# A change to a kernel

A Trainium2 kernel in Tile for eight cores. Each change is traced through the code before it is run; then its result is given, and at the end why.

## The reference

~~~python
import jax, jax.numpy as jnp
from jax import lax
import numpy as np
D_MODEL = 1024
BATCH = 1
SEQ = 1024
DEPTH = 1
D_PLE = 256
HEAD_DIM = 64
ROPE_DIM = HEAD_DIM // 4
ROPE_THETA = 500000.0
N_HEADS_A = 8
N_HEADS_B = 8
WIDTH_A = N_HEADS_A * HEAD_DIM
WIDTH_B = N_HEADS_B * HEAD_DIM
N_IDX_HEADS = 8
IDX_DIM = 64
TOPK_MAX = 256
Q_BLOCK = 128
EPS = 1e-6
NEG = -1e30
SPLITS = (WIDTH_A, HEAD_DIM, HEAD_DIM, WIDTH_A,
          N_IDX_HEADS * IDX_DIM, IDX_DIM, N_IDX_HEADS,
          WIDTH_B, WIDTH_B, WIDTH_B, N_HEADS_B, WIDTH_B)
D_IN = sum(SPLITS)
kernel_name = "hybrid_dsa_fox_gated_block"
def _offsets():
    offs, acc = [], 0
    for w in SPLITS[:-1]:
        acc += w
        offs.append(acc)
    return offs
def rmsnorm(x, g):
    xf = x.astype(jnp.float32)
    y = xf * lax.rsqrt(jnp.mean(xf * xf, axis=-1, keepdims=True) + EPS) * g.astype(jnp.float32)
    return y.astype(x.dtype)
def partial_rope(x, pos):
    half = ROPE_DIM // 2
    freqs = ROPE_THETA ** (-jnp.arange(half, dtype=jnp.float32) / half)
    ang = pos.astype(jnp.float32)[:, None] * freqs[None, :]
    cos = jnp.cos(ang)[None, :, None, :]
    sin = jnp.sin(ang)[None, :, None, :]
    x1 = x[..., :half].astype(jnp.float32)
    x2 = x[..., half:ROPE_DIM].astype(jnp.float32)
    rot = jnp.concatenate([x1 * cos - x2 * sin, x2 * cos + x1 * sin], axis=-1).astype(x.dtype)
    return jnp.concatenate([rot, x[..., ROPE_DIM:]], axis=-1)
def to_blocks(t):
    B, S = t.shape[:2]
    t = t.reshape((B, S // Q_BLOCK, Q_BLOCK) + t.shape[2:])
    return jnp.moveaxis(t, 1, 0)
def from_blocks(t):
    t = jnp.moveaxis(t, 0, 1)
    return t.reshape((t.shape[0], t.shape[1] * t.shape[2]) + t.shape[3:])
def dsa_branch(qa, ka, va, qi, ki, wi):
    B, S = ka.shape[:2]
    topk = min(TOPK_MAX, S // 4)
    nb = S // Q_BLOCK
    key_pos = jnp.arange(S)
    scale = HEAD_DIM ** -0.5
    def block(args):
        blk, q_blk, qi_blk, wi_blk = args
        q_pos = blk * Q_BLOCK + jnp.arange(Q_BLOCK)
        causal = key_pos[None, :] <= q_pos[:, None]
        dots = jnp.einsum('bqhd,bsd->bqhs', qi_blk, ki)
        score = jnp.einsum('bqhs,bqh->bqs', jax.nn.relu(dots).astype(jnp.float32),
                           wi_blk.astype(jnp.float32))
        score = jnp.where(causal[None], score, -jnp.inf)
        _, sel = lax.top_k(score, topk)
        k_sel = jax.vmap(lambda k, i: k[i])(ka, sel)
        v_sel = jax.vmap(lambda v, i: v[i])(va, sel)
        logits = jnp.einsum('bqhd,bqkd->bhqk', q_blk, k_sel).astype(jnp.float32) * scale
        valid = sel <= q_pos[None, :, None]
        logits = jnp.where(valid[:, None], logits, NEG)
        probs = jax.nn.softmax(logits, axis=-1).astype(v_sel.dtype)
        return jnp.einsum('bhqk,bqkd->bqhd', probs, v_sel)
    out = lax.map(block, (jnp.arange(nb), to_blocks(qa), to_blocks(qi), to_blocks(wi)))
    return from_blocks(out)
def fox_branch(qb, kb, vb, log_f):
    B, S = qb.shape[:2]
    nb = S // Q_BLOCK
    key_pos = jnp.arange(S)
    scale = HEAD_DIM ** -0.5
    c = jnp.cumsum(log_f, axis=1)
    c_k = jnp.transpose(c, (0, 2, 1))
    def block(args):
        blk, q_blk, cq_blk = args
        q_pos = blk * Q_BLOCK + jnp.arange(Q_BLOCK)
        causal = key_pos[None, :] <= q_pos[:, None]
        logits = jnp.einsum('bqhd,bshd->bhqs', q_blk, kb).astype(jnp.float32) * scale
        logits = logits + jnp.transpose(cq_blk, (0, 2, 1))[..., None] - c_k[:, :, None, :]
        logits = jnp.where(causal[None, None], logits, NEG)
        probs = jax.nn.softmax(logits, axis=-1).astype(vb.dtype)
        return jnp.einsum('bhqs,bshd->bqhd', probs, vb)
    out = lax.map(block, (jnp.arange(nb), to_blocks(qb), to_blocks(c)))
    return from_blocks(out)
def setup_float32(seed: int = 0) -> dict:
    key = jax.random.key(0)
    ks = jax.random.split(key, 14)
    f32 = jnp.float32
    nrm = lambda k, shape, fan_in: jax.random.normal(k, shape, f32) * (fan_in ** -0.5)
    x = jax.random.normal(ks[0], (BATCH, SEQ, D_MODEL), f32)
    p = jax.random.normal(ks[1], (DEPTH, BATCH, SEQ, D_PLE), f32)
    w_in = nrm(ks[2], (DEPTH, D_MODEL, D_IN), D_MODEL)
    b_forget = jax.random.uniform(ks[3], (DEPTH, N_HEADS_B), f32, 1.0, 5.0)
    w_branch_a = nrm(ks[4], (DEPTH, WIDTH_A, D_MODEL), WIDTH_A)
    w_branch_b = nrm(ks[5], (DEPTH, WIDTH_B, D_MODEL), WIDTH_B)
    w_merge = nrm(ks[6], (DEPTH, D_MODEL, 2 * D_MODEL), D_MODEL)
    w_out = nrm(ks[7], (DEPTH, D_MODEL, D_MODEL), D_MODEL)
    g_pre = 1.0 + 0.02 * jax.random.normal(ks[8], (DEPTH, D_MODEL), f32)
    g_post = 1.0 + 0.02 * jax.random.normal(ks[9], (DEPTH, D_MODEL), f32)
    w_ple = nrm(ks[10], (DEPTH, D_PLE, D_MODEL), D_PLE)
    w_ple_gate = nrm(ks[11], (DEPTH, D_MODEL, D_MODEL), D_MODEL)
    g_ple = 1.0 + 0.02 * jax.random.normal(ks[12], (DEPTH, D_MODEL), f32)
    return {"x": x, "p": p, "w_in": w_in, "b_forget": b_forget,
            "w_branch_a": w_branch_a, "w_branch_b": w_branch_b, "w_merge": w_merge,
            "w_out": w_out, "g_pre": g_pre, "g_post": g_post, "w_ple": w_ple,
            "w_ple_gate": w_ple_gate, "g_ple": g_ple}
def reference_float32(x, p, w_in, b_forget, w_branch_a, w_branch_b, w_merge, w_out,
              g_pre, g_post, w_ple, w_ple_gate, g_ple):
    B, S, _ = x.shape
    pos = jnp.arange(S)
    offs = _offsets()
    idx_scale = (N_IDX_HEADS ** -0.5) * (IDX_DIM ** -0.5)
    for i in range(DEPTH):
        h = rmsnorm(x, g_pre[i])
        proj = h @ w_in[i]
        (qa, ka, va, gate_a, qi, ki, wi, qb, kb, vb, fb, gate_b) = jnp.split(proj, offs, axis=-1)
        qa = partial_rope(qa.reshape(B, S, N_HEADS_A, HEAD_DIM), pos)
        ka = partial_rope(ka.reshape(B, S, 1, HEAD_DIM), pos).reshape(B, S, HEAD_DIM)
        qi = partial_rope(qi.reshape(B, S, N_IDX_HEADS, IDX_DIM), pos)
        ki = partial_rope(ki.reshape(B, S, 1, IDX_DIM), pos).reshape(B, S, IDX_DIM)
        wi = wi * idx_scale
        att_a = dsa_branch(qa, ka, va, qi, ki, wi).reshape(B, S, WIDTH_A)
        y_a = (att_a * jax.nn.silu(gate_a)) @ w_branch_a[i]
        log_f = jax.nn.log_sigmoid(fb.astype(jnp.float32) + b_forget[i].astype(jnp.float32))
        att_b = fox_branch(qb.reshape(B, S, N_HEADS_B, HEAD_DIM),
                           kb.reshape(B, S, N_HEADS_B, HEAD_DIM),
                           vb.reshape(B, S, N_HEADS_B, HEAD_DIM), log_f).reshape(B, S, WIDTH_B)
        y_b = (att_b * jax.nn.silu(gate_b)) @ w_branch_b[i]
        m_a, m_b = jnp.split(jax.nn.sigmoid(h @ w_merge[i]), 2, axis=-1)
        out = (m_a * y_a + m_b * y_b) @ w_out[i]
        x = x + rmsnorm(out, g_post[i])
        e = p[i] @ w_ple[i]
        gate = jax.nn.sigmoid(x @ w_ple_gate[i])
        x = x + rmsnorm(gate * e, g_ple[i])
    return x
_drawn_inputs = setup_float32
def setup_float32(seed=0):
    import zlib
    import numpy as np
    out = dict(_drawn_inputs(seed))
    spreads = {}
    factors = {'g_post': 14.755, 'g_ple': 20.0}
    for name, (base, spread) in spreads.items():
        noise = np.random.default_rng([zlib.crc32(name.encode()), seed]).standard_normal(out[name].shape)
        drawn = base * np.exp(spread * noise) if base else spread * noise
        out[name] = __import__('jax').numpy.asarray(drawn.astype(out[name].dtype))
    for name, factor in factors.items():
        out[name] = (out[name] * factor).astype(out[name].dtype)
    return out
def setup_inputs():
    return {k: jnp.asarray(v).astype(jnp.bfloat16) for k, v in setup_float32(0).items()}
def reference(**inputs):
    out = reference_float32(**{k: v.astype(jnp.float32) for k, v in inputs.items()})
    return jax.tree.map(lambda v: v.astype(jnp.bfloat16), out)
~~~

## The kernel

This version passes the check below. Parts that the changes do not touch are left out, as marked.

~~~python
import numpy as np
import ml_dtypes
import concourse.bass as bass
from concourse import mybir
from concourse.dve_ops import TENSOR_TENSOR_REDUCE_ADD_MAX
BF = mybir.dt.bfloat16
F32 = mybir.dt.float32
ALU = mybir.AluOpType
ACT = mybir.ActivationFunctionType
AX = mybir.AxisListType
G8 = [list(range(8))]
NEG = -1e30
# ... lines 13 to 24 left out
def _isf(p):
    from math import erfc, sqrt
    out = np.empty_like(p)
# ... lines 28 to 37 left out
def _consts():
    c = {}
    c["ident"] = np.eye(128, dtype=ml_dtypes.bfloat16)
    q = np.arange(128)
    tri = np.where(q[None, :] <= q[:, None], 0.0, NEG).astype(ml_dtypes.bfloat16)
    c["tri"] = tri
    c["triT"] = np.ascontiguousarray(tri.T)
    j = np.arange(1920)
    c["cmask"] = np.where(j[None, :] - q[:, None] - 896 <= 0, 0.0, NEG).astype(ml_dtypes.bfloat16)
    fr = (np.float32(500000.0) ** (-np.arange(8, dtype=np.float32) / np.float32(8))).astype(np.float32)
    ang = np.arange(1024, dtype=np.float32)[:, None] * fr[None, :]
    c["rope"] = np.concatenate([np.cos(ang), np.sin(ang)], axis=1).astype(np.float32)
    c["qpos"] = np.arange(1024, dtype=np.float32)[:, None].copy()
    n = np.arange(1, 1025, dtype=np.float64)
# ... lines 52 to 63 stand in the diff
        st[:, i - 1] = 3.0 ** -i
        if i < NROUND:
            st[:, 8 + 2 * i] = -3.0 ** -i + 3.0 ** -(i + 1)
            st[:, 9 + 2 * i] = -3.0 ** -i + 2 * 3.0 ** -(i + 1)
    st[:, 8] = 1.0 / 3
    st[:, 9] = 2.0 / 3
    st[:, 24:32] = 514 + 2 * np.arange(8)
    c["steptab"] = st
    c["upper"] = (q[:, None] <= q[None, :]).astype(np.float32)
    d = np.zeros((8, 8), np.float32)
    d[np.arange(8), np.arange(8)] = 1.0
    c["delta"] = d
    return c
def kernel(tc, ins, outs):
# ... lines 78 to 80 left out
    pid = nc.sync.partition_id()
    w_in = ins["w_in"][0].rearrange("(t k) c -> k t c", k=128)
    PE, DVE = mybir.EngineType.PE, mybir.EngineType.DVE
    with tc.sbuf_pool(name="sb", bufs=1) as sb, tc.psum_pool(name="ps", bufs=2) as ps:
        T = lambda shape, dt, name, **kw: sb.tile(shape, dt, name=name, **kw)
        def mm_tile(name):
            return ps.tile([128, 1024], F32, name=name, tag="mm", bufs=2)
        def sm_tile(name):
            return ps.tile([128, 512], F32, name=name, tag="sm", bufs=2)
        def tp_tile(name):
            return ps.tile([128, 1024], BF, name=name, tag="tp", bufs=2)
        xt = T([128, 1024], BF, "xt")
        nc.sync.dma_start(xt[:], ins["x"][0])
        gpre = T([128, 1024], BF, "gpre")
# ... lines 95 to 104 stand in the diff
        rope = T([128, 16], F32, "rope")
        nc.sync.dma_start(rope[:], C["rope"][bass.ds(pid * 128, 128), :])
# ... lines 107 to 127 stand in the diff
        nc.sync.dma_start(tri[:], C["tri"][:, :])
        triT = T([128, 128], BF, "triT")
        nc.sync.dma_start(triT[:], C["triT"][:, :])
        delta = T([8, 8], F32, "delta")
        nc.sync.dma_start(delta[:], C["delta"][:, :])
        ones_f = T([128, 128], F32, "ones_f")
        nc.gpsimd.memset(ones_f[:], 1.0)
        ones_b = T([128, 1], BF, "ones_b")
        nc.gpsimd.memset(ones_b[:], 1.0)
        mhalf = T([128, 1], F32, "mhalf")
        nc.gpsimd.memset(mhalf[:], -0.5)
        phalf = T([128, 1], F32, "phalf")
        nc.gpsimd.memset(phalf[:], 0.5)
        junka = T([128, 1024], BF, "junka")
        junkv = T([128, 1024], BF, "junkv")
        def rstd_of(ssq, scale, name):
            ms = T([128, 1], F32, name + "_ms")
            nc.vector.tensor_scalar(ms[:], ssq[:], scale, 1e-6, ALU.mult, ALU.add)
            r = T([128, 1], F32, name + "_r")
            nc.gpsimd.tensor_tensor(r[:], ms[:], mhalf[:], ALU.pow)
            return r
        def transpose_rows(dst, src, n, name, eng):
            t = tp_tile(name)
            for k in range(n):
                nc.tensor.transpose(t[:, k * 128:(k + 1) * 128], src[:, k * 128:(k + 1) * 128], ident[:])
            if eng == "a":
                nc.scalar.copy(dst, t[:, 0:n * 128].rearrange("p (a b) -> p a b", b=128))
            else:
                nc.vector.tensor_copy(dst, t[:, 0:n * 128].rearrange("p (a b) -> p a b", b=128))
        def alltoall(dst, src, stream, pat="R p S f -> S p R f"):
            with tc.collective(replica_groups=G8, shared_outs=[dst], sems=1, stream=stream) as cc:
                (recv,) = cc.sems
                inc = cc.remote_dma_broadcast_einops(dst, src, remote_sem=recv, rearrange=pat)
                cc.wait_inc(recv, inc, acquire=[dst])
        def allgather(dst, src, stream, pat="R p f -> S p R f"):
            with tc.collective(replica_groups=G8, shared_outs=[dst], sems=1, stream=stream) as cc:
                (recv,) = cc.sems
                inc = cc.remote_dma_broadcast_einops(dst, src, remote_sem=recv, repeat=pat)
                cc.wait_inc(recv, inc, acquire=[dst])
        ssq = T([128, 1], F32, "ssq")
        nc.scalar.activation(junka[:], xt[:], ACT.Square, accum_out=ssq[:])
        rpre = rstd_of(ssq, 1.0 / 1024, "pre")
        y = T([128, 1024], F32, "y", tag="fA")
        nc.vector.scalar_tensor_tensor(y[:], xt[:], rpre[:], gpre[:], ALU.mult, ALU.mult)
        hi = T([128, 1024], BF, "hi", tag="s_hi")
        nc.scalar.copy(hi[:], y[:])
        lo = T([128, 1024], BF, "lo", tag="s_lo")
        nc.vector.tensor_sub(lo[:], y[:], hi[:])
        hT = T([128, 8, 128], BF, "hT", tag="s_hT")
        lT = T([128, 8, 128], BF, "lT", tag="s_lT")
        transpose_rows(hT[:], hi, 8, "tph", "v")
# ... lines 179 to 185 stand in the diff
            t = T([128, 4, nh, 8], F32, name)
            x1, x2 = qf[:, :, 0:8], qf[:, :, 8:16]
            nc.vector.tensor_tensor(t[:, 0], x1, cosb, ALU.mult)
            nc.vector.tensor_tensor(t[:, 1], x2, sinb, ALU.mult)
            nc.vector.tensor_tensor(t[:, 2], x2, cosb, ALU.mult)
            nc.vector.tensor_tensor(t[:, 3], x1, sinb, ALU.mult)
            nc.vector.tensor_tensor(x1, t[:, 0], t[:, 1], ALU.subtract)
# ... lines 193 to 204 stand in the diff
            nc.vector.tensor_scalar(wi[:], pki[:, 64:72], float(512 ** -0.5), None, ALU.mult)
            rope_apply(kif, 1, "ropek")
            kdup = T([128, 3, 2, 64], BF, "kdup")
            nc.vector.tensor_copy(kdup[:, 0], kif[:].broadcast_to([128, 2, 64]))
            nc.vector.tensor_sub(kdup[:, 1], kif[:].broadcast_to([128, 2, 64]), kdup[:, 0])
            tk = tp_tile("tk")
            for k in range(2):
                nc.tensor.transpose(tk[:, k * 128:(k + 1) * 128], kdup[:, k].rearrange("p a b -> p (a b)"), ident[:])
# ... lines 213 to 227 stand in the diff
            transpose_rows(qiT[:], qis[:].rearrange("p a b c -> p (a b c)"), 8, "tqi", "a")
            cc.wait_inc(sh, ih, acquire=[hall[:]])
            cc.wait_inc(s1, i1, acquire=[k1[:]])
            pk = mm_tile("pk")
            for k in range(8):
                nc.tensor.matmul(pk[:, 512:640], hT[:, k], wqkv[:, k, 512:640], start=(k == 0), stop=(k == 7))
            for k in range(8):
# ... lines 235 to 246 stand in the diff
            nc.vector.tensor_reduce(kp2[:, 193:194], na[:], AX.X, ALU.max)
            nc.vector.tensor_copy(kdup[:, 2], qaf[:, 8].unsqueeze(1).broadcast_to([128, 2, 64]))
            tk2 = tp_tile("tk2")
            nc.tensor.transpose(tk2[:, 0:128], kdup[:, 2].rearrange("p a b -> p (a b)"), ident[:])
            nc.vector.tensor_copy(kp2[0:64, 0:128], tk2[0:64, 0:128])
            i2 = cc.remote_dma_broadcast_einops(k2[:], kp2[:], remote_sem=s2, repeat="R p f -> S p R f")
            cc.wait_inc(s2, i2, acquire=[k2[:]])
        def late(shape, name, src):
            t = T(shape, BF, name)
            idx = (slice(0, 1),) + (0,) * (len(shape) - 2) + (slice(0, 1),)
            nc.gpsimd.tensor_copy(t[idx], k2[0:1, 0, 192:193])
            nc.sync.dma_start(t[:], src)
            return t
        wbb = late([128, 4, 1024], "wbb", ins["w_branch_b"][0].rearrange("(t k) c -> k t c", k=128))
        wba = late([128, 4, 1024], "wba", ins["w_branch_a"][0].rearrange("(t k) c -> k t c", k=128))
        pt = late([128, 256], "pt", ins["p"][0, 0])
        wple = late([128, 2, 1024], "wple", ins["w_ple"][0].rearrange("(t k) c -> k t c", k=128))
        wout = late([128, 8, 1024], "wout", ins["w_out"][0].rearrange("(t k) c -> k t c", k=128))
        gpost = late([128, 1024], "gpost", ins["g_post"][0].partition_broadcast(128))
        gple = late([128, 1024], "gple", ins["g_ple"][0].partition_broadcast(128))
        wgate = late([128, 8, 1024], "wgate", ins["w_ple_gate"][0].rearrange("(t k) c -> k t c", k=128))
# ... lines 268 to 270 left out
        for j in range(2):
            for h in range(8):
                pi = ps.tile([128, 512], F32, name="pi", tag="sm", bufs=2)
                nc.tensor.matmul(pi[:], qiT[:, h], k1[:, 4 * j:4 * j + 4, 0:128], start=True, stop=False)
                nc.tensor.matmul(pi[:], qiT[:, h], k1[:, 4 * j:4 * j + 4, 128:256], start=False, stop=True)
                rl = T([128, 512], F32, "rl", bufs=3)
                if j == 0:
                    nc.scalar.activation(rl[:], pi[:], ACT.Relu, accum_out=racc[:, h:h + 1])
                else:
                    nc.scalar.activation(rl[:], pi[:], ACT.Relu)
                dst = sc[:, j * 512:(j + 1) * 512]
                prev = cmask[:, j * 512:(j + 1) * 512] if h == 0 else dst
                nc.vector.scalar_tensor_tensor(dst, rl[:], wi[:, h:h + 1], prev, ALU.mult, ALU.add)
            if j == 0:
                am = T([128, 8], F32, "am")
                mu = T([128, 1], F32, "mu")
                nc.vector.tensor_tensor_reduce(am[:], racc[:], wi[:], 1.0, 0.0, ALU.mult, ALU.add, accum_out=mu[:])
                vq = T([128, 1], F32, "vq")
                nc.vector.tensor_tensor_reduce(rj[:], am[:], am[:], 1.0, 0.0, ALU.mult, ALU.add, accum_out=vq[:])
                sdr = T([128, 1], F32, "sdr")
                nc.gpsimd.tensor_tensor(sdr[:], vq[:], phalf[:], ALU.pow)
                lo0 = T([128, 1], F32, "lo0")
                nc.vector.scalar_tensor_tensor(lo0[:], mu[:], rowtab[:, 0:1], rowtab[:, 2:3], ALU.mult, ALU.add)
                nc.vector.scalar_tensor_tensor(lo0[:], sdr[:], rowtab[:, 1:2], lo0[:], ALU.mult, ALU.add)
                w0 = T([128, 1], F32, "w0")
                nc.vector.tensor_scalar(w0[:], sdr[:], rowtab[:, 3:4], None, ALU.mult)
# ... lines 297 to 301 left out
                nc.vector.tensor_scalar(tt[:, 0], wtab[:, 8:10], lo0[:], None, ALU.add)
        dd = T([128, 1024], F32, "dd", tag="fB")
        for i in range(NROUND):
            cs = T([128, 2], F32, "cs", bufs=2)
            nc.vector.tensor_scalar(junkv[:], sc[:], tt[:, i, 0:1], -256.0, ALU.is_lt, ALU.add, accum_out=cs[:, 0:1])
            nc.scalar.activation(junka[:], sc[:], ACT.Sign, scale=-1.0, bias=tt[:, i, 1:2], accum_out=cs[:, 1:2])
            if i in (1, 2):
                hh = slice((i - 1) * 512, i * 512)
                nc.scalar.activation(dd[:, hh], sc[:, hh], ACT.Identity, bias=nlo0[:])
            hs = T([128, 1], F32, "hs", bufs=2)
            gj = T([128, 2], F32, "gj", bufs=2)
            nc.vector.tensor_scalar(gj[:], cs[:], 512.25, 0.0, ALU.is_le, ALU.add, accum_out=hs[:])
            wb = wtab[:, i:i + 1].broadcast_to([128, 2])
            base = T([128, 2], F32, "base", bufs=2)
            if i < NROUND - 1:
                nc.gpsimd.tensor_tensor(base[:], tt[:, i, 0:1].broadcast_to([128, 2]), wtab[:, 10 + 2 * i:12 + 2 * i], ALU.add)
                nc.vector.scalar_tensor_tensor(tt[:, i + 1], wb, hs[:], base[:], ALU.mult, ALU.add)
            else:
                nc.vector.scalar_tensor_tensor(tt[:, i + 1], wb, hs[:], tt[:, i, 0:1].broadcast_to([128, 2]), ALU.mult, ALU.add)
        tm_ = tt[:, NROUND, 0:1]
        sfin = T([128, 1], F32, "sfin")
        nc.scalar.activation(junka[:], sc[:], ACT.Sign, scale=-1.0, bias=tm_, accum_out=sfin[:])
        md = T([128, 1024], F32, "md", tag="fC")
# ... lines 325 to 331 left out
        nc.vector.tensor_tensor_reduce(j8[:], oh[:], m8[:], 1.0, 0.0, ALU.mult, ALU.add, accum_out=thr[:])
        maskb = T([128, 1024], BF, "maskb")
        badt = T([128, 1], F32, "badt")
        nc.vector.scalar_tensor_tensor(badt[:], thr[:], 0.0, rowtab[:, 4:5], ALU.is_le, ALU.mult)
        nc.vector.tensor_scalar(maskb[:], dd[:], thr[:], NEG, ALU.is_lt, ALU.mult)
        qab = T([128, 8, 64], BF, "qab")
        nc.vector.tensor_scalar(qab[:], qaf[:, 0:8], 0.125, None, ALU.mult)
        qaT = T([72, 8, 128], BF, "qaT")
        nc.gpsimd.memset(qaT[64:72], 0.0)
        tqa = tp_tile("tqa")
# ... lines 342 to 350 stand in the diff
                nc.tensor.matmul(pj[:], wqk[:, k], hall[:, 4 * j:4 * j + 4, k], start=(k == 0), stop=(k == 7))
            nc.scalar.mul(qT[0:64, j * 512:(j + 1) * 512], pj[0:64], 0.125)
            nc.vector.tensor_copy(kT[0:64, j * 512:(j + 1) * 512], pj[64:128])
            sq = T([128, 512], BF, "sq", bufs=2)
            nc.scalar.activation(sq[:], pj[:], ACT.Square)
            for r in range(4):
                nc.tensor.matmul(pn[:, 4 * j + r:4 * j + r + 1], sq[:, r * 128:(r + 1) * 128], ones_b[:], start=True, stop=True)
# ... lines 358 to 412 stand in the diff
        cf = T([128, 8], F32, "cf")
        tF = T([128, 1], F32, "tF")
        nc.vector.tensor_scalar(cf[:], pn[:, 0:8], LIM, 0.0, ALU.is_gt, ALU.add, accum_out=tF[:])
        nc.vector.tensor_add(tA[:], tA[:], tF[:])
        pf = sm_tile("pf")
        nc.tensor.matmul(pf[0:1, 0:1], ones_f[:, 0:1], tA[:], start=True, stop=False)
        nc.tensor.matmul(pf[0:1, 0:1], ones_f[:, 0:1], badt[:], start=False, stop=True)
# ... lines 420 to 422 left out
        with tc.If(vflag > 0):
            rmax = T([128, 1], F32, "rmax")
            rmin = T([128, 1], F32, "rmin")
            nc.vector.tensor_reduce(rmax[:], sc[:], AX.X, ALU.max)
            nc.vector.scalar_tensor_tensor(md[:], cmask[:], -2.0, sc[:], ALU.mult, ALU.add)
            nc.vector.tensor_reduce(rmin[:], md[:], AX.X, ALU.min)
# ... lines 429 to 433 left out
            tb = T([128, 1], F32, "tb")
            nc.vector.scalar_tensor_tensor(tb[:], rng[:], -0.005, rmin[:], ALU.mult, ALU.add)
            nc.vector.tensor_add(tb[:], tb[:], steps[:, 0:1])
            cnt = T([128, 1], F32, "cnt")
            gs = T([128, 1], F32, "gs")
            for i in range(NITER):
                nc.vector.tensor_scalar(junkv[:], sc[:], tb[:], 0.0, ALU.is_ge, ALU.add, accum_out=cnt[:])
                nc.vector.tensor_scalar(gs[:], cnt[:], 255.5, steps[:, i:i + 1], ALU.is_ge, ALU.mult)
                nxt = i + 1 if i < NITER - 1 else i
                nc.vector.scalar_tensor_tensor(tb[:], gs[:], tb[:], steps[:, nxt:nxt + 1], ALU.add, ALU.subtract)
            nc.vector.tensor_scalar(maskb[:], sc[:], tb[:], NEG, ALU.is_lt, ALU.mult)
            ma = T([128, 8], F32, "ma")
            for h in range(8):
                pe = mm_tile("pe")
                for j in range(2):
                    nc.tensor.matmul(pe[:, j * 512:(j + 1) * 512], qaT[0:64, h], k2[0:64, 4 * j:4 * j + 4, 0:128], start=True, stop=True)
                nc.vector.custom_op(TENSOR_TENSOR_REDUCE_ADD_MAX, out=md[:], in0=pe[:], in1=maskb[:], s0=-3e38, s1=1.0, accum_out=ma[:, h:h + 1])
            mneg = T([128, 8], BF, "mneg")
            nc.vector.tensor_scalar(mneg[:], ma[:], -1.0, None, ALU.mult)
            tm = tp_tile("tm")
            nc.tensor.transpose(tm[0:8, 0:128], mneg[:], ident[:])
# ... lines 455 to 458 left out
            for i in range(8):
                n = (i + 1) * 128
                pl = mm_tile("plm")
                for c0 in range(0, n, 512):
# ... lines 463 to 465 left out
                    if last:
                        nc.tensor.matmul(pl[:, n - 128:n], ident[:], tri[:], start=False, stop=True)
                nc.vector.tensor_reduce(mb[:, i:i + 1], pl[:, 0:n], AX.X, ALU.max)
            nc.vector.tensor_scalar(qaug[:, :, 6], mb[:], -1.0, None, ALU.mult)
            aug_to(qT, qaug, "tqa3")
        pTf = T([128, 8, 1024], BF, "pTf", tag="wown")
        for j in range(8):
            n = 1024 - j * 128
            pl = mm_tile("pl2")
            for c0 in range(0, n, 512):
                c1 = min(n, c0 + 512)
                nc.tensor.matmul(pl[:, c0:c1], kT[0:71, j * 128:(j + 1) * 128], qT[0:71, j * 128 + c0:j * 128 + c1], start=True, stop=c0 > 0)
                if c0 == 0:
                    nc.tensor.matmul(pl[:, 0:128], ident[:], triT[:], start=False, stop=True)
            nc.scalar.activation(pTf[:, j, j * 128:1024], pl[:, 0:n], ACT.Exp)
        send2 = T([128, 8, 64], BF, "send2")
        rden = T([128, 8], F32, "rden")
        for i in range(8):
            po = sm_tile("po")
            for j in range(i + 1):
                nc.tensor.matmul(po[:, 0:65], pTf[:, j, i * 128:(i + 1) * 128], vaug[:, j], start=(j == 0), stop=(j == i))
            nc.vector.reciprocal(rden[:, i:i + 1], po[:, 64:65])
            nc.vector.scalar_tensor_tensor(send2[:, i], po[:, 0:64], rden[:, i:i + 1], sgb[:, i], ALU.mult, ALU.mult)
        recv2 = T([128, 8, 64], BF, "recv2")
        alltoall(recv2[:], send2[:], "b")
        oa = mm_tile("oa")
        id4 = ident[:].unsqueeze(1).broadcast_to([128, 4, 128])
        for b in range(8):
            pTa = T([128, 1024], BF, "pTa", bufs=3)
            for j in range(2):
                pl = sm_tile("pa")
                nc.tensor.matmul(pl[:], k2[0:72, b, 0:128], qaT[:, 4 * j:4 * j + 4], start=True, stop=False)
                nc.tensor.matmul(pl[:], maskb[:, b * 128:(b + 1) * 128], id4, start=False, stop=True)
                nc.scalar.activation(pTa[:, j * 512:(j + 1) * 512], pl[:], ACT.Exp)
            for h in range(8):
                bank = (h // 4) * 512 + (h % 4) * 65
                nc.tensor.matmul(oa[:, bank:bank + 65], pTa[:, h * 128:(h + 1) * 128], k2[:, b, 128:193], start=(b == 0 and h % 4 == 0), stop=(b == 7), skip_group_check=True)
        oav = oa[:].rearrange("p (a c) -> p a c", a=2)[:, :, 0:260].rearrange("p a (h d) -> p a h d", d=65)
        rda = T([128, 2, 4, 1], F32, "rda")
        nc.vector.reciprocal(rda[:], oav[:, :, :, 64:65])
        ga = T([128, 512], BF, "ga")
        for a in range(2):
# ... lines 508 to 513 stand in the diff
        transpose_rows(gbT[:], gbf, 4, "tgb", "a")
        pyb = mm_tile("pyb")
        for j in range(2):
            for k in range(4):
                nc.tensor.matmul(pyb[:, j * 512:(j + 1) * 512], gbT[:, k], wbb[:, k, j * 512:(j + 1) * 512], start=(k == 0), stop=(k == 3))
        mview = recv1[:, :, 0:256].rearrange("p (a c) f -> p a c f", a=2)
        ub = T([128, 4, 256], F32, "ub", tag="fB")
        nc.vector.scalar_tensor_tensor(ub[:], mview[:, 1], 1.0, pyb[:].rearrange("p (c f) -> p c f", f=256), ALU.add, ALU.mult)
# ... lines 522 to 577 stand in the diff
~~~

## The check

Each version is built for the chip and then run in the instruction-level simulator with its race detector on. The run must end, and the outputs must be finite and agree with the reference within bounds. A version can fail by a data race, a semaphore race, a deadlock, NaN or inf, wrong values, a read of memory that it has not written, or a refusal by the build. The simulator fills memory that was never written with NaN and refuses most reads of bytes that still belong to an earlier tile. Tile gives a tile its slot at its first write; tiles of one tag take their slots in the order in which the code first writes them, while other ready work may be reordered; a deadlock over slots is found when the kernel is built.

## Change 1, to the kernel above

~~~diff
--- before.py
+++ after.py
@@ -52,12 +52,13 @@
     act = (n > 256).astype(np.float64)
     z = _isf(np.clip(TGT / n, 1e-3, 1 - 0.5 / n))
     sc = np.sqrt(np.pi - 1.0) / 512
-    rt = np.zeros((1024, 8), np.float32)
+    rt = np.zeros((1024, 16), np.float32)
     rt[:, 0] = act / 512
     rt[:, 1] = (z - SPAN) * sc * act
     rt[:, 2] = -1e29 * (1 - act)
     rt[:, 3] = 2 * SPAN * sc * act
     rt[:, 4] = act
+    rt[np.arange(1024), 8 + np.arange(1024) // 128] = 1.0
     c["rowtab"] = rt
     st = np.zeros((128, 32), np.float32)
     for i in range(1, NROUND + 1):
@@ -95,10 +96,11 @@
         nc.scalar.dma_start(gpre[:], ins["g_pre"][0].partition_broadcast(128))
         ident = T([128, 128], BF, "ident")
         nc.scalar.dma_start(ident[:], C["ident"][:, :])
-        wown = T([128, 8, 1224], BF, "wown", tag="wown")
-        widx = wown[:, :, 640:1224]
+        wown = T([128, 8, 1232], BF, "wown", tag="wown")
+        widx = wown[:, :, 640:1232]
         wqkv = wown[:, :, 0:640]
         nc.sync.dma_start(widx[:, :, 512:584], w_in[:, :, 1664:1736])
+        nc.sync.dma_start(widx[:, :, 584:592], w_in[:, :, 3272:3280])
         for a in range(2):
             nc.sync.dma_start(widx[:, 4 * a:4 * a + 4, 0:512], w_in[:, 4 * a:4 * a + 4, 1152:1664])
         nc.sync.dma_start(wqkv[:, :, 512:640], w_in[:, :, 512:640])
@@ -107,21 +109,20 @@
         nc.sync.dma_start(wqkv[:, :, 0:512], w_in[:, :, 0:512])
         cmask = T([128, 1024], BF, "cmask")
         nc.sync.dma_start(cmask[:], C["cmask"][:, bass.ds(896 - pid * 128, 1024)])
-        rowtab = T([128, 8], F32, "rowtab")
+        rowtab = T([128, 16], F32, "rowtab")
         nc.sync.dma_start(rowtab[:], C["rowtab"][bass.ds(pid * 128, 128), :])
         steptab = T([128, 32], F32, "steptab")
         nc.sync.dma_start(steptab[:], C["steptab"][:, :])
         wqk = T([128, 8, 128], BF, "wqk")
         nc.sync.dma_start(wqk[:, :, 0:64], w_in[:, :, bass.ds(pid * 64 + 1736, 64)])
         nc.sync.dma_start(wqk[:, :, 64:128], w_in[:, :, bass.ds(pid * 64 + 2248, 64)])
-        wrow = T([128, 8, 449], BF, "wrow", tag="wrow")
+        wrow = T([128, 8, 448], BF, "wrow", tag="wrow")
         nc.sync.dma_start(wrow[:, :, 0:256], ins["w_merge"][0].rearrange("(t k) c -> k t c", k=128))
         nc.sync.dma_start(wrow[:, :, 256:320], w_in[:, :, bass.ds(pid * 64 + 640, 64)])
         nc.sync.dma_start(wrow[:, :, 320:384], w_in[:, :, bass.ds(pid * 64 + 3280, 64)])
         nc.sync.dma_start(wrow[:, :, 384:448], w_in[:, :, bass.ds(pid * 64 + 2760, 64)])
-        nc.sync.dma_start(wrow[:, :, 448:449], w_in[:, :, bass.ds(pid + 3272, 1)])
-        bfg = T([128, 1], BF, "bfg")
-        nc.sync.dma_start(bfg[:], ins["b_forget"][0][bass.ds(pid, 1)].partition_broadcast(128))
+        bfg = T([128, 8], BF, "bfg")
+        nc.scalar.dma_start(bfg[:], ins["b_forget"][0].partition_broadcast(128))
         upper = T([128, 128], F32, "upper")
         nc.sync.dma_start(upper[:], C["upper"][:, :])
         tri = T([128, 128], BF, "tri")
@@ -179,7 +180,7 @@
         transpose_rows(lT[:], lo, 8, "tpl", "a")
         hall = T([128, 8, 8, 128], BF, "hall", tag="hall")
         k1 = T([128, 8, 256], BF, "k1", tag="k1")
-        k2 = T([128, 8, 196], BF, "k2")
+        k2 = T([128, 8, 212], BF, "k2")
         def rope_apply(qf, nh, name):
             cosb = rope[:, 0:8].unsqueeze(1).broadcast_to([128, nh, 8])
             sinb = rope[:, 8:16].unsqueeze(1).broadcast_to([128, nh, 8])
@@ -193,12 +194,11 @@
             nc.vector.tensor_tensor(x2, t[:, 2], t[:, 3], ALU.add)
         with tc.collective(replica_groups=G8, shared_outs=[hall[:], k1[:], k2[:]], sems=3, stream="h") as cc:
             sh, s1, s2 = cc.sems
-            ih = cc.remote_dma_broadcast_einops(hall[:].rearrange("p r t f -> p r (t f)"), hT[:].rearrange("p t f -> p (t f)"), remote_sem=sh, repeat="R p f -> S p R f")
             pki = sm_tile("pki")
             for k in range(8):
-                nc.tensor.matmul(pki[:, 0:72], hT[:, k], widx[:, k, 512:584], start=(k == 0), stop=False)
-            for k in range(8):
-                nc.tensor.matmul(pki[:, 0:72], lT[:, k], widx[:, k, 512:584], start=False, stop=(k == 7))
+                nc.tensor.matmul(pki[:, 0:80], hT[:, k], widx[:, k, 512:592], start=(k == 0), stop=False)
+            for k in range(8):
+                nc.tensor.matmul(pki[:, 0:80], lT[:, k], widx[:, k, 512:592], start=False, stop=(k == 7))
             kif = T([128, 1, 64], F32, "kif")
             nc.vector.tensor_copy(kif[:, 0], pki[:, 0:64])
             wi = T([128, 8], F32, "wi")
@@ -213,15 +213,16 @@
             kp1 = T([128, 256], BF, "kp1")
             nc.vector.tensor_copy(kp1[:], tk[:, 0:256])
             i1 = cc.remote_dma_broadcast_einops(k1[:], kp1[:], remote_sem=s1, repeat="R p f -> S p R f")
+            ih = cc.remote_dma_broadcast_einops(hall[:].rearrange("p r t f -> p r (t f)"), hT[:].rearrange("p t f -> p (t f)"), remote_sem=sh, repeat="R p f -> S p R f")
             pq = mm_tile("pq")
             for k in range(8):
                 nc.tensor.matmul(pq[:, 0:512], hT[:, k], widx[:, k, 0:512], start=(k == 0), stop=False)
             for k in range(8):
                 nc.tensor.matmul(pq[:, 0:512], lT[:, k], widx[:, k, 0:512], start=False, stop=(k == 7))
-            qif = T([128, 8, 64], F32, "qif")
+            qif = T([128, 8, 64], F32, "qif", tag="qif")
             nc.scalar.copy(qif[:].rearrange("p a b -> p (a b)"), pq[:, 0:512])
             rope_apply(qif, 8, "ropei")
-            qis = T([128, 8, 2, 64], BF, "qis")
+            qis = T([128, 8, 2, 64], BF, "qis", tag="qis")
             nc.scalar.copy(qis[:, :, 0], qif[:])
             nc.vector.tensor_sub(qis[:, :, 1], qif[:], qis[:, :, 0])
             qiT = T([128, 8, 128], BF, "qiT")
@@ -235,12 +236,19 @@
                 nc.tensor.matmul(pk[:, 0:512], hT[:, k], wqkv[:, k, 0:512], start=(k == 0), stop=(k == 7))
             qaf = T([128, 9, 64], F32, "qaf")
             nc.scalar.copy(qaf[:].rearrange("p a b -> p (a b)"), pk[:, 0:576])
-            kp2 = T([128, 196], BF, "kp2")
+            kp2 = T([128, 212], BF, "kp2")
+            fbz = T([128, 8], F32, "fbz")
+            nc.vector.tensor_tensor(fbz[:], pki[:, 72:80], bfg[:], ALU.add)
+            az = T([128, 8], F32, "az")
+            nc.scalar.activation(az[:], fbz[:], ACT.Abs)
+            nc.scalar.activation(az[:], az[:], ACT.Exp, scale=-1.0)
+            nc.scalar.activation(az[:], az[:], ACT.Ln, bias=1.0)
+            nc.vector.scalar_tensor_tensor(kp2[:, 196:212].bitcast(F32), fbz[:], 0.0, az[:], ALU.min, ALU.subtract)
             nc.gpsimd.memset(kp2[64:128, 0:128], 1.0)
             nc.gpsimd.memset(kp2[:, 192:196], 1.0)
             nc.vector.tensor_copy(kp2[:, 128:192], pk[:, 576:640])
             rope_apply(qaf, 9, "ropea")
-            sqa = T([128, 9, 64], F32, "sqa")
+            sqa = T([128, 9, 64], BF, "sqa")
             nc.scalar.activation(sqa[:], qaf[:], ACT.Square)
             na = T([128, 9], F32, "na")
             nc.vector.tensor_reduce(na[:], sqa[:], AX.X, ALU.add)
@@ -342,9 +350,38 @@
         for h in range(8):
             nc.tensor.transpose(tqa[0:64, h * 128:(h + 1) * 128], qab[:, h], ident[:])
         nc.scalar.copy(qaT[0:64], tqa[0:64].rearrange("p (a b) -> p a b", b=128))
+        lfa = k2[:, :, 196:212].bitcast(F32)
+        lx = T([128, 8, 8], F32, "lx")
+        nc.gpsimd.memset(lx[:, 0], 0.0)
+        for r in range(1, 8):
+            nc.gpsimd.tensor_tensor(lx[:, r], lx[:, r - 1], lfa[:, r - 1], ALU.add)
+        pc = ps.tile([128, 512], F32, name="pc", tag="tp", bufs=2)
+        nc.tensor.matmul(pc[:, 0:64].rearrange("p (a b) -> p a b", b=8), upper[:], lfa, start=True, stop=False)
+        nc.tensor.matmul(pc[:, 0:64], ones_f[:], lx[:].rearrange("p a b -> p (a b)"), start=False, stop=True)
+        csel = T([128, 8, 8], F32, "csel")
+        nc.vector.tensor_tensor(csel[:], pc[:, 0:64].rearrange("p (a b) -> p a b", b=8), rowtab[:, 8:16].unsqueeze(1).broadcast_to([128, 8, 8]), ALU.mult)
+        kaug = T([128, 8, 7], BF, "kaug")
+        qaug = T([128, 8, 7], BF, "qaug")
+        nc.gpsimd.memset(kaug[:], 1.0)
+        nc.gpsimd.memset(qaug[:, :, 0:3], 1.0)
+        nc.gpsimd.memset(qaug[:, :, 6:7], 0.0)
+        cpos = T([128, 8], F32, "cpos")
+        nc.vector.tensor_reduce(cpos[:], csel[:], AX.X, ALU.add)
+        for i in range(3):
+            nc.vector.tensor_copy(qaug[:, :, 3 + i], cpos[:])
+            nc.vector.tensor_scalar(kaug[:, :, i], qaug[:, :, 3 + i], -1.0, None, ALU.mult)
+            if i < 2:
+                nc.vector.tensor_sub(cpos[:], cpos[:], qaug[:, :, 3 + i])
+        def aug_to(dst, src, name):
+            t = tp_tile(name)
+            for r in range(8):
+                nc.tensor.transpose(t[0:7, r * 128:(r + 1) * 128], src[:, r], ident[:])
+            nc.vector.tensor_copy(dst[64:71], t[0:7])
         qT = T([71, 1024], BF, "qT")
         kT = T([71, 1024], BF, "kT")
-        pn = ps.tile([128, 512], F32, name="pn", tag="mm", bufs=2)
+        aug_to(kT, kaug, "tka")
+        aug_to(qT, qaug, "tqa2")
+        pn = ps.tile([128, 512], F32, name="pn", tag="tp", bufs=2)
         for j in range(2):
             pj = sm_tile("pj")
             for k in range(8):
@@ -358,55 +395,21 @@
         send1 = T([128, 8, 320], BF, "send1")
         sgb = T([128, 8, 64], BF, "sgb")
         vaug = T([128, 8, 65], BF, "vaug")
-        fbz = T([128, 8], F32, "fbz")
-        bfs = T([128, 1], F32, "bfs")
-        nc.vector.tensor_copy(bfs[:], bfg[:])
         nc.gpsimd.memset(vaug[:, :, 64:65], 1.0)
-        for r in range(8):
-            pr = sm_tile("pr")
-            for k in range(8):
-                nc.tensor.matmul(pr[:, 0:449], hall[:, r, k], wrow[:, k], start=(k == 0), stop=(k == 7))
-            th = T([128, 128], F32, "th", bufs=2)
-            nc.scalar.activation(send1[:, r, 0:256], pr[:, 0:256], ACT.Tanh, scale=0.5)
-            nc.scalar.activation(th[:], pr[:, 256:384], ACT.Tanh, scale=0.5)
-            nc.vector.scalar_tensor_tensor(send1[:, r, 256:320], th[:, 0:64], 1.0, pr[:, 256:320], ALU.add, ALU.mult)
-            nc.vector.scalar_tensor_tensor(sgb[:, r], th[:, 64:128], 1.0, pr[:, 320:384], ALU.add, ALU.mult)
-            nc.vector.tensor_copy(vaug[:, r, 0:64], pr[:, 384:448])
-            nc.vector.tensor_scalar(fbz[:, r:r + 1], pr[:, 448:449], bfs[:], None, ALU.add)
+        for r in range(0, 8, 2):
+            pr = ps.tile([128, 2, 512], F32, name="pr", tag="mm", bufs=2)
+            for q in range(2):
+                for k in range(8):
+                    nc.tensor.matmul(pr[:, q, 0:448], hall[:, r + q, k], wrow[:, k], start=(k == 0), stop=(k == 7))
+            th = T([128, 2, 128], F32, "th", bufs=2)
+            rr = slice(r, r + 2)
+            nc.scalar.activation(send1[:, rr, 0:256], pr[:, :, 0:256], ACT.Tanh, scale=0.5)
+            nc.scalar.activation(th[:], pr[:, :, 256:384], ACT.Tanh, scale=0.5)
+            nc.vector.scalar_tensor_tensor(send1[:, rr, 256:320], th[:, :, 0:64], 1.0, pr[:, :, 256:320], ALU.add, ALU.mult)
+            nc.vector.scalar_tensor_tensor(sgb[:, rr], th[:, :, 64:128], 1.0, pr[:, :, 320:384], ALU.add, ALU.mult)
+            nc.vector.tensor_copy(vaug[:, rr, 0:64], pr[:, :, 384:448])
         recv1 = T([128, 8, 320], BF, "recv1")
         alltoall(recv1[:], send1[:], "m")
-        az = T([128, 8], F32, "az")
-        nc.scalar.activation(az[:], fbz[:], ACT.Abs)
-        nc.scalar.activation(az[:], az[:], ACT.Exp, scale=-1.0)
-        nc.scalar.activation(az[:], az[:], ACT.Ln, bias=1.0)
-        lf = T([128, 8], F32, "lf")
-        nc.vector.scalar_tensor_tensor(lf[:], fbz[:], 0.0, az[:], ALU.min, ALU.subtract)
-        lx = T([128, 8], F32, "lx")
-        nc.vector.memset(lx[:, 0:1], 0.0)
-        for r in range(1, 8):
-            nc.vector.tensor_add(lx[:, r:r + 1], lx[:, r - 1:r], lf[:, r - 1:r])
-        pc = sm_tile("pc")
-        nc.tensor.matmul(pc[:, 0:8], upper[:], lf[:], start=True, stop=False)
-        nc.tensor.matmul(pc[:, 0:8], ones_f[:], lx[:], start=False, stop=True)
-        kaug = T([128, 8, 7], BF, "kaug")
-        qaug = T([128, 8, 7], BF, "qaug")
-        nc.gpsimd.memset(kaug[:], 1.0)
-        nc.gpsimd.memset(qaug[:, :, 0:3], 1.0)
-        nc.gpsimd.memset(qaug[:, :, 6:7], 0.0)
-        cpos = T([128, 8], F32, "cpos")
-        nc.vector.tensor_copy(cpos[:], pc[:, 0:8])
-        for i in range(3):
-            nc.vector.tensor_copy(qaug[:, :, 3 + i], cpos[:])
-            nc.vector.tensor_scalar(kaug[:, :, i], qaug[:, :, 3 + i], -1.0, None, ALU.mult)
-            if i < 2:
-                nc.vector.tensor_sub(cpos[:], cpos[:], qaug[:, :, 3 + i])
-        def aug_to(dst, src, name):
-            t = tp_tile(name)
-            for r in range(8):
-                nc.tensor.transpose(t[0:7, r * 128:(r + 1) * 128], src[:, r], ident[:])
-            nc.vector.tensor_copy(dst[64:71], t[0:7])
-        aug_to(kT, kaug, "tka")
-        aug_to(qT, qaug, "tqa2")
         ca = T([128, 8], F32, "ca")
         tA = T([128, 1], F32, "tA")
         nc.vector.tensor_scalar(ca[:], k2[:, :, 193], LIM, 0.0, ALU.is_gt, ALU.add, accum_out=tA[:])
@@ -508,6 +511,22 @@
             gt = T([128, 4, 64], F32, "gt", bufs=2)
             nc.vector.tensor_tensor(gt[:], oav[:, a, :, 0:64], rda[:, a].broadcast_to([128, 4, 64]), ALU.mult)
             nc.vector.tensor_tensor(ga[:, a * 256:(a + 1) * 256].rearrange("p (h d) -> p h d", d=64), gt[:], recv1[:, a * 4:a * 4 + 4, 256:320], ALU.mult)
+        pT2 = T([128, 2, 128], BF, "pT2")
+        transpose_rows(pT2[:], pt, 2, "tpp", "v")
+        ee = T([128, 1024], F32, "ee", tag="wrow")
+        ag = T([128, 1024], F32, "ag")
+        for j in range(2):
+            ple = sm_tile("ple")
+            for k in range(2):
+                nc.tensor.matmul(ple[:], pT2[:, k], wple[:, k, j * 512:(j + 1) * 512], start=(k == 0), stop=(k == 1))
+            nc.vector.tensor_copy(ee[:, j * 512:(j + 1) * 512], ple[:])
+        xT = T([128, 8, 128], BF, "xT", tag="qis")
+        transpose_rows(xT[:], xt, 8, "txt", "v")
+        for j in range(2):
+            pag = sm_tile("pag")
+            for k in range(8):
+                nc.tensor.matmul(pag[:], xT[:, k], wgate[:, k, j * 512:(j + 1) * 512], start=(k == 0), stop=(k == 7))
+            nc.vector.tensor_copy(ag[:, j * 512:(j + 1) * 512], pag[:])
         gbT = T([128, 4, 128], BF, "gbT")
         gbf = T([128, 512], BF, "gbf")
         nc.vector.tensor_copy(gbf[:].rearrange("p (a b) -> p a b", b=64), recv2[:])
@@ -522,56 +541,69 @@
         gaT = T([128, 4, 128], BF, "gaT")
         transpose_rows(gaT[:], ga, 4, "tga", "a")
         pya = mm_tile("pya")
-        for j in range(2):
+        pw = mm_tile("pw")
+        ua = T([128, 4, 256], F32, "ua", tag="fC")
+        u = T([128, 1024], BF, "u", tag="s_hi")
+        uT = T([128, 8, 128], BF, "uT", tag="s_hT")
+        pyv = pya[:].rearrange("p (c f) -> p c f", f=256)
+        H = [slice(0, 512), slice(512, 1024)]
+        def half_T(dst, src, j, name, eng):
+            t = tp_tile(name)
             for k in range(4):
-                nc.tensor.matmul(pya[:, j * 512:(j + 1) * 512], gaT[:, k], wba[:, k, j * 512:(j + 1) * 512], start=(k == 0), stop=(k == 3))
-        ua = T([128, 4, 256], F32, "ua", tag="fC")
-        nc.vector.scalar_tensor_tensor(ua[:], mview[:, 0], 1.0, pya[:].rearrange("p (c f) -> p c f", f=256), ALU.add, ALU.mult)
-        u = T([128, 1024], BF, "u", tag="s_hi")
-        nc.vector.tensor_add(u[:], ua[:].rearrange("p a b -> p (a b)"), ub[:].rearrange("p a b -> p (a b)"))
-        uT = T([128, 8, 128], BF, "uT", tag="s_hT")
-        transpose_rows(uT[:], u, 8, "tu", "a")
-        pw = mm_tile("pw")
-        for j in range(2):
-            for k in range(8):
-                nc.tensor.matmul(pw[:, j * 512:(j + 1) * 512], uT[:, k], wout[:, k, j * 512:(j + 1) * 512], start=(k == 0), stop=(k == 7))
-        ssq2 = T([128, 1], F32, "ssq2")
-        nc.scalar.activation(junka[:], pw[:], ACT.Square, scale=0.25, accum_out=ssq2[:])
-        rpost = rstd_of(ssq2, 1.0 / 1024, "post")
-        rpost4 = T([128, 1], F32, "rpost4")
-        nc.vector.tensor_scalar(rpost4[:], rpost[:], 0.25, None, ALU.mult)
+                nc.tensor.transpose(t[:, k * 128:(k + 1) * 128], src[:, j * 512 + k * 128:j * 512 + (k + 1) * 128], ident[:])
+            v = t[:, 0:512].rearrange("p (a b) -> p a b", b=128)
+            if eng == "a":
+                nc.scalar.copy(dst[:, 4 * j:4 * j + 4], v)
+            else:
+                nc.vector.tensor_copy(dst[:, 4 * j:4 * j + 4], v)
+        for j in range(2):
+            for k in range(4):
+                nc.tensor.matmul(pya[:, H[j]], gaT[:, k], wba[:, k, H[j]], start=(k == 0), stop=(k == 3))
+            c2 = slice(2 * j, 2 * j + 2)
+            nc.vector.scalar_tensor_tensor(ua[:, c2], mview[:, 0, c2], 1.0, pyv[:, c2], ALU.add, ALU.mult)
+            nc.vector.tensor_add(u[:, H[j]], ua[:, c2].rearrange("p a b -> p (a b)"), ub[:, c2].rearrange("p a b -> p (a b)"))
+            half_T(uT, u, j, "tu", "a")
+        for kh in range(2):
+            for j in range(2):
+                for k in range(4 * kh, 4 * kh + 4):
+                    nc.tensor.matmul(pw[:, H[j]], uT[:, k], wout[:, k, H[j]], start=(k == 0), stop=(k == 7))
+        ssq2 = T([128, 2], F32, "ssq2")
+        tb = T([128, 1024], BF, "tb", tag="s_lo")
+        tbT = T([128, 8, 128], BF, "tbT", tag="s_lT")
+        for j in range(2):
+            nc.vector.tensor_tensor(tb[:, H[j]], pw[:, H[j]], gpost[:, H[j]], ALU.mult)
+            nc.scalar.activation(junka[:, H[j]], pw[:, H[j]], ACT.Square, accum_out=ssq2[:, j:j + 1])
+            half_T(tbT, tb, j, "ttb", "a")
+        pg = mm_tile("pg")
+        for kh in range(2):
+            for j in range(2):
+                for k in range(4 * kh, 4 * kh + 4):
+                    nc.tensor.matmul(pg[:, H[j]], tbT[:, k], wgate[:, k, H[j]], start=(k == 0), stop=(k == 7))
+        def rstd2(ssq, scale, eps, name):
+            ms = T([128, 1], F32, name + "_ms")
+            nc.vector.tensor_add(ms[:], ssq[:, 0:1], ssq[:, 1:2])
+            nc.vector.tensor_scalar(ms[:], ms[:], scale, eps, ALU.mult, ALU.add)
+            r = T([128, 1], F32, name + "_r")
+            nc.gpsimd.tensor_tensor(r[:], ms[:], mhalf[:], ALU.pow)
+            return r
+        rpost4 = rstd2(ssq2, 1.0 / 1024, 16e-6, "post")
         x2 = T([128, 1024], F32, "x2", tag="fA")
         nc.vector.scalar_tensor_tensor(x2[:], pw[:], rpost4[:], gpost[:], ALU.mult, ALU.mult)
         nc.vector.tensor_add(x2[:], x2[:], xt[:])
-        x2b = T([128, 1024], BF, "x2b", tag="s_lo")
-        nc.scalar.copy(x2b[:], x2[:])
-        x2T = T([128, 8, 128], BF, "x2T", tag="s_lT")
-        transpose_rows(x2T[:], x2b, 8, "tx2", "a")
-        pT2 = T([128, 2, 128], BF, "pT2")
-        transpose_rows(pT2[:], pt, 2, "tpp", "v")
-        ple = mm_tile("ple")
-        for j in range(2):
-            for k in range(2):
-                nc.tensor.matmul(ple[:, j * 512:(j + 1) * 512], pT2[:, k], wple[:, k, j * 512:(j + 1) * 512], start=(k == 0), stop=(k == 1))
-        ee = T([128, 1024], F32, "ee", tag="wrow")
-        nc.scalar.copy(ee[:], ple[:])
-        pg = mm_tile("pg")
-        for j in range(2):
-            for k in range(8):
-                nc.tensor.matmul(pg[:, j * 512:(j + 1) * 512], x2T[:, k], wgate[:, k, j * 512:(j + 1) * 512], start=(k == 0), stop=(k == 7))
-        tg = T([128, 1024], F32, "tg", tag="fB")
-        nc.scalar.activation(tg[:], pg[:], ACT.Tanh, scale=0.5)
+        lg = T([128, 1024], F32, "lg", tag="fB")
         z = T([128, 1024], F32, "z", tag="k1")
-        nc.vector.scalar_tensor_tensor(z[:], tg[:], 1.0, ee[:], ALU.add, ALU.mult)
-        ssq3 = T([128, 1], F32, "ssq3")
-        nc.scalar.activation(junka[:], z[:], ACT.Square, scale=0.5, accum_out=ssq3[:])
-        rple = rstd_of(ssq3, 1.0 / 1024, "ple")
-        rple2 = T([128, 1], F32, "rple2")
-        nc.vector.tensor_scalar(rple2[:], rple[:], 0.5, None, ALU.mult)
-        zn = T([128, 1024], F32, "zn", tag="fC")
-        nc.vector.scalar_tensor_tensor(zn[:], z[:], rple2[:], gple[:], ALU.mult, ALU.mult)
-        of = T([128, 1024], BF, "of")
-        nc.vector.tensor_add(of[:], zn[:], x2[:])
+        zg = T([128, 1024], F32, "zg", tag="fC")
+        ssq3 = T([128, 2], F32, "ssq3")
+        for j in range(2):
+            nc.vector.scalar_tensor_tensor(lg[:, H[j]], pg[:, H[j]], rpost4[:], ag[:, H[j]], ALU.mult, ALU.add)
+            nc.scalar.activation(lg[:, H[j]], lg[:, H[j]], ACT.Tanh, scale=0.5)
+            nc.vector.scalar_tensor_tensor(z[:, H[j]], lg[:, H[j]], 1.0, ee[:, H[j]], ALU.add, ALU.mult)
+            nc.scalar.activation(junka[:, H[j]], z[:, H[j]], ACT.Square, accum_out=ssq3[:, j:j + 1])
+        nc.vector.tensor_tensor(zg[:], z[:], gple[:], ALU.mult)
+        rple2 = rstd2(ssq3, 1.0 / 1024, 4e-6, "ple")
+        of = T([128, 1024], BF, "of", tag="qif")
+        for j in range(2):
+            nc.vector.scalar_tensor_tensor(of[:, H[j]], zg[:, H[j]], rple2[:], x2[:, H[j]], ALU.mult, ALU.add)
         oall = T([128, 8, 1024], BF, "oall", tag="hall")
         allgather(oall[:], of[:], "o")
         nc.sync.dma_start(out[0].rearrange("(r p) f -> p r f", r=8), oall[:])
~~~

### Trace

1. The diff in order.
 - Constants: `rt` grows to 16 columns, with a one-hot of the 128-row block in columns 8 to 15.
 - Loads: `wown` is 1232 wide, with forget columns at `widx[584:592]`. `rowtab` is 16 wide, `wrow` 448, `bfg` [128,8].
 - `k2` and `kp2` are 212 wide. `pki` gains columns 72:80. The `hall` send follows the `k1` send. `qif` and `qis` get tags.
 - log f is computed locally into `kp2[:, 196:212]` as F32. `sqa` becomes BF.
 - The cumulative sum and augmentation rows move up. `pc` and `pn` use tag `tp`.
 - `pr` holds two row blocks in tag `mm`.
 - The tail gains `ee`, `xT`, `ag` early, splits into halves, and folds scales into `rstd2`.

2. Weight columns. Running sums of SPLITS are 512, 576, 640, 1152, 1664, 1728, 1736, 2248, 2760, 3272, 3280, 3792. `w_in[:, :, 3272:3280]` is therefore `fb`, all eight heads. `widx = wown[:, :, 640:1232]` is 592 wide, so 584:592 is its last slice and 512:592 gives ki (64), wi (8), fb (8). `pki[:, 72:80]` is fb; both the hT and lT passes cover 0:80.

3. Does `pki` survive until `fbz`? It is an `sm` tile, now read after `pk`. Tiles first written in between are tk (`tp`), pq (`mm`), tqi (`tp`) and pk (`mm`). The first `pi` takes the other `sm` slot; the second can take `pki`'s after `fbz`, which needs only `pki` and `bfg`. No cycle.

4. Is the F32 view of `kp2` legal and fully written? Column 196 is byte 392, a multiple of 4, and 16 BF columns are 8 floats. In `k2` a row is 424 bytes, 106 floats, so block offsets stay aligned, meeting the Trainium skill's SBUF rule on operand start alignment. Writers of `kp2`: 0:128 by the tk2 copy (partitions 0–63) and the memset (64–127), 128:192 by the pk copy, 192:196 by memset with 193 replaced, 196:212 by the DVE subtract. No byte is unwritten before the send. The transfer has BF on both sides, so nothing is cast and the float bits arrive intact; low halves resembling BF NaN are never used in BF arithmetic.

5. Cumulative sum. `lx[:, 0]` is 0, `lx[:, 1]` = lf0, `lx[:, 4]` = lf0+..+lf3, `lx[:, 7]` = lf0+..+lf6. `upper.T @ lfa` gives the inclusive prefix inside each block, and `ones_f` adds earlier blocks' totals. Output column is r*8+head in both matmuls, one view [128,8,8], the other flat, so addresses agree; start is true only on the first. `csel` multiplies by `rowtab[:, 8:16]`, whose rows pid*128.. have the one at 8+pid, broadcast over r. The X reduction leaves [128, r] for head pid, the old `cpos`. GpSimd reads only SBUF here, and DVE has one PSUM input.

6. Slots of `tp`. Order is tqa, pc, tka, tqa2, pn, each 2 KiB and one bank. tka can take tqa's slot (freed by the qaT copy). tqa2 can take pc's (freed by csel). pn can take tka's (freed by the kT copy). pn stays until `cf`, before the If where tm and tqa3 follow; no printed tile of the tag comes between. Closed.

7. `pr` is [128,2,512] F32, two banks. Each q accumulates in its own bank, 448 of 512 columns. Trips r=0, 2, 4, 6 write row slices 0:2 through 6:8, covering `send1`, `sgb` and `vaug`. The slices 256:320, 320:384 and 384:448 match the `wrow` loads; the removed column 448 has no reader left.

8. Collective order. `hall` still goes out from `hT`, now after `k1`, with its own semaphore `sh`; waits remain sh, s1, s2. Every core runs the same order and neither send depends on a wait placed before it; each send has its own semaphore, so no wait gains a second incrementer.

9. Tail PSUM. `mm` order: oa, pyb, pya, pw, pg. pya can take oa's slot after `gt`; pw can take pyb's after `ub`; pg can take pya's after the second `ua`. pw is read again by `x2` while pg sits elsewhere. In the pw loop, kh=0 reads uT 0..3 (half j=0) and kh=1 reads 4..7; start at k=0 falls once in each of two banks, so neither group clears the other's bits.

10. Could the shared tags cycle? xT over qis: 2048 bytes each, qis last read by the tqi transposes. `of` over qif, 2048 each, qif last read for qis. lg after ub, zg after ua, tb after lo, tbT after lT, ee after wrow. Every earlier occupant has finished without needing the later one. In `tb`, the If's tile has its own default tag.

11. Arithmetic. (sum(pw²)/1024 + 16e-6)^-0.5 equals 0.25 times the old rpost. (sum(z²)/1024 + 4e-6)^-0.5 equals 0.5 times the old rple. The gate input x2@wgate is xt@wgate (`ag`) plus rpost4 times (pw*gpost)@wgate (`pg`), exact by row scaling; BF rounding of `tb` resembles that of the old x2b. `na` from a BF `sqa` is still F32 and feeds only the limit test.

12. Space. Changes padded to 32 bytes: wown +128, rowtab +32, wrow −32, k2 +256, kp2 +32, sqa −1152, lx +224, csel +256, lf and bfs −64, th +1024, of −2048, ag +4096, small statistics −64. Net +2688. Summing printed tiles with `sc` as a separate 4096-byte tile and small left-out tiles estimated gives about 215,100; with `sc` on a shared tag such as fA, about 211,000. The Trainium skill gives about 208 KiB usable (212,992). The allocation line of `sc` is left out, so the total cannot be decided and no overflow is shown.

13. Weighing. No printed line yields a race, cycle, unwritten read or wrong value. The riskiest new access is the F32 view inside `k2`, closed by the 424-byte row and the complete writes of `kp2`. What remains is the undecided space total. The forecast is a pass, with a build refusal as the main alternative.

Verdict before the run: it passes the check (chance of passing: 68 in 100).

### Result

The version produced NaN or inf.

~~~text
concourse.bass_interp.WorkerFailure: Worker process crashed during simulation: 1 (exit code 1), 7 (exit code 1)
Worker 1 raised bass_rust.NonfiniteError: kp2_290 has 2 nan elements, 0.007370283018867925%
(The other workers' errors are in this exception's `raised`, and on stderr.)
~~~

## Trying a fix

Workers 1 and 7 stopped; the count is worker 1's. Its percentage, 2 in 27,136, is 128 x 212, so the check took all of `kp2` as BF elements. The line `kp2[:, 196:212].bitcast(F32)`, added by the change, puts eight floats per partition there. The low half of a finite float is arbitrary mantissa bits, and about 1 pattern in 256 has the BF exponent of NaN or inf. Inputs to `az` and `fbz` are finite, so the BF send of `kp2` meets such halves. Step 4 took them for harmless. The repair must send only BF values: a rounded part in 196:204 and its remainder in 204:212, added again in F32 after arrival. No other printed line uses a bitcast except the receiving `lfa`.

~~~diff
--- before.py
+++ after.py
@@ -244,5 +244,7 @@
             nc.scalar.activation(az[:], az[:], ACT.Exp, scale=-1.0)
             nc.scalar.activation(az[:], az[:], ACT.Ln, bias=1.0)
-            nc.vector.scalar_tensor_tensor(kp2[:, 196:212].bitcast(F32), fbz[:], 0.0, az[:], ALU.min, ALU.subtract)
+            nc.vector.scalar_tensor_tensor(az[:], fbz[:], 0.0, az[:], ALU.min, ALU.subtract)
+            nc.vector.tensor_copy(kp2[:, 196:204], az[:])
+            nc.vector.tensor_sub(kp2[:, 204:212], az[:], kp2[:, 196:204])
             nc.gpsimd.memset(kp2[64:128, 0:128], 1.0)
             nc.gpsimd.memset(kp2[:, 192:196], 1.0)
@@ -351,5 +353,6 @@
             nc.tensor.transpose(tqa[0:64, h * 128:(h + 1) * 128], qab[:, h], ident[:])
         nc.scalar.copy(qaT[0:64], tqa[0:64].rearrange("p (a b) -> p a b", b=128))
-        lfa = k2[:, :, 196:212].bitcast(F32)
+        lfa = T([128, 8, 8], F32, "lfa", tag="lfs")
+        nc.vector.tensor_tensor(lfa[:], k2[:, :, 196:204], k2[:, :, 204:212], ALU.add)
         lx = T([128, 8, 8], F32, "lx")
         nc.gpsimd.memset(lx[:, 0], 0.0)
@@ -357,7 +360,7 @@
             nc.gpsimd.tensor_tensor(lx[:, r], lx[:, r - 1], lfa[:, r - 1], ALU.add)
         pc = ps.tile([128, 512], F32, name="pc", tag="tp", bufs=2)
-        nc.tensor.matmul(pc[:, 0:64].rearrange("p (a b) -> p a b", b=8), upper[:], lfa, start=True, stop=False)
+        nc.tensor.matmul(pc[:, 0:64].rearrange("p (a b) -> p a b", b=8), upper[:], lfa[:], start=True, stop=False)
         nc.tensor.matmul(pc[:, 0:64], ones_f[:], lx[:].rearrange("p a b -> p (a b)"), start=False, stop=True)
-        csel = T([128, 8, 8], F32, "csel")
+        csel = T([128, 8, 8], F32, "csel", tag="lfs")
         nc.vector.tensor_tensor(csel[:], pc[:, 0:64].rearrange("p (a b) -> p a b", b=8), rowtab[:, 8:16].unsqueeze(1).broadcast_to([128, 8, 8]), ALU.mult)
         kaug = T([128, 8, 7], BF, "kaug")
~~~

Every element of `kp2` is now a finite BF value, so the message cannot return. Two BF parts keep about 16 bits of log f, a relative error near 2^-17, small in the cumulative sum. Width stays 212. `lfa` shares its 256 bytes with `csel`, which is written after `pc` has consumed `lfa` and `lx`, so no space is added and no cycle arises. A race or wrong value that the early stop hid is the remaining risk. Chance of passing: 85 in 100.

The patched version passed the check.

The run confirms that two BF parts clear the check and keep the outputs within bounds; on a chip the patched version was not run. The patch removes the bit patterns that the check reported, and gives up exact fp32 transport of log f; it works around this check and mends no wrong value. "The repair must send only BF values" is too strong: the check needs finite elements only in the type of the view through which they are read. "the BF send of `kp2` meets such halves" names the right access: the send is the only printed read of `kp2`, and it takes the whole tile in BF.

## Why change 1 failed

The rule is inferred from the message's percentage, which counts 128 x 212 elements: the nonfinite check read `kp2` in the type of the view through which the send reads it, `kp2[:]` in BF, and the bitcast on the write did not change that view. Before the change `fbz`, `az` and `lf` were separate F32 tiles and log f never entered `kp2` or `k2`.

On a chip only the checker objects: both ends of the failing send are BF, hence no cast, and `lfa` reads the columns back as F32 (not run).

The trace in hindsight. Step 4 wrote that "low halves resembling BF NaN are never used in BF arithmetic." It assumed that the simulator judges finiteness by later arithmetic, without testing in which type each read, the send's included, views the bytes. The printed code shows `kp2` and `k2` declared BF, `.bitcast(F32)` only on the one write into `kp2` and on the read `lfa` of `k2`, and a send that names `kp2[:]` whole in BF. With 1024 such halves on each core, about four hits per core were to be expected if the low bits are evenly spread, and the check lists NaN or inf as a failure of its own, beside wrong values.

Step 13 then called the F32 view inside `k2`, the receiving end of the same bytes, closed by alignment and complete writes, which answer a misaligned address and an unwritten byte but not the BF view through which the send reads those bytes from `kp2`.

Step 12's net of +2688 recounts correctly; its two totals rest on estimates. The build refusal that step 13 kept as main alternative did not occur, since simulation began, and the patched version, which adds no space, passed.

To carry over. When a change packs fp32 values into a tile declared bf16 through a bitcast, read the lower halves as bf16 wherever a read, a send's included, takes them without a bitcast: this simulator can report them as NaN in the type of that view even when every later consumer reads the bytes as fp32.
